# A change to a kernel

A Trainium2 kernel in raw Bass. Each change is traced through the code before it is run; then its result is given, and at the end why.

## The inputs

From the reference program:

~~~python
D_MODEL = 1024
BATCH = 1
SEQ = 512
DEPTH = 2
GRID_W = 64
CTX_LEN = 256
HEAD_DIM = 64
A_HEADS = 8
A_KV_HEADS = 2
B_HEADS = 8
WIN_R = 8
WIN_C = 16
C_HEADS = 4
C_DK = 128
C_DV = 128
CONV_K = 5
CHUNK = 64
Q_BLOCK = 128
D_FF = 4 * D_MODEL
N_BRANCH = 3
ROPE_BASE = 10000.0
EPS = 1e-6
A_Q = A_HEADS * HEAD_DIM
A_KV = A_KV_HEADS * HEAD_DIM
B_W = B_HEADS * HEAD_DIM
C_K = C_HEADS * C_DK
C_V = C_HEADS * C_DV
BRANCH_W = A_Q
IN_SPLITS = (A_Q, A_KV, A_KV, B_W, B_W, B_W, 2 * C_K + C_V, C_V, 2 * C_HEADS, 2 * C_HEADS, N_BRANCH * D_MODEL)
IN_OFFSETS = [int(o) for o in np.cumsum(IN_SPLITS)[:-1]]
N_IN = sum(IN_SPLITS)
F32 = jnp.float32
kernel_name = 'hybrid_dit_gqa_natten_gdelta'
_drawn_inputs = setup_inputs
def setup_inputs(seed: int = 0) -> dict:
    key = jax.random.key(seed)
    ks = jax.random.split(key, 24)
    def nrm(k, shape, scale):
        return scale * jax.random.normal(k, shape, F32)
    def gain(k, shape):
        return 1.0 + 0.02 * jax.random.normal(k, shape, F32)
    dt = jnp.exp(jax.random.uniform(ks[10], (DEPTH, 2, C_HEADS), F32, math.log(1e-3), math.log(1e-1)))
    return {
        'x': nrm(ks[0], (BATCH, SEQ, D_MODEL), 1.0),
        'c': nrm(ks[1], (BATCH, D_MODEL), 1.0),
        'ctx': nrm(ks[2], (BATCH, CTX_LEN, D_MODEL), 1.0),
        'c_ctx': nrm(ks[3], (D_MODEL,), 1.0),
        'w_mod': nrm(ks[4], (DEPTH, D_MODEL, 6 * D_MODEL), 0.5 * D_MODEL ** -0.5),
        'b_mod': nrm(ks[5], (DEPTH, 6 * D_MODEL), 0.01),
        'norm_mix': gain(ks[6], (DEPTH, D_MODEL)),
        'w_in': nrm(ks[7], (DEPTH, D_MODEL, N_IN), D_MODEL ** -0.5),
        'q_norm_a': gain(ks[8], (DEPTH, HEAD_DIM)),
        'k_norm_a': gain(ks[9], (DEPTH, HEAD_DIM)),
        'rpb_b': nrm(ks[11], (DEPTH, B_HEADS, 2 * WIN_R - 1, 2 * WIN_C - 1), 0.1),
        'conv_c': nrm(ks[12], (DEPTH, CONV_K, 2 * C_K + C_V), CONV_K ** -0.5),
        'a_log_c': jnp.log(jax.random.uniform(ks[13], (DEPTH, 2, C_HEADS), F32, 1.0, 16.0)),
        'dt_bias_c': dt + jnp.log(-jnp.expm1(-dt)),
        'o_norm_c': gain(ks[14], (DEPTH, C_DV)),
        'w_branch': nrm(ks[15], (DEPTH, N_BRANCH, BRANCH_W, D_MODEL), BRANCH_W ** -0.5),
        'w_out': nrm(ks[16], (DEPTH, D_MODEL, D_MODEL), D_MODEL ** -0.5),
        'norm_ffn': gain(ks[17], (DEPTH, D_MODEL)),
        'w_ffn1': nrm(ks[18], (DEPTH, D_MODEL, D_FF), D_MODEL ** -0.5),
        'w_ffn2': nrm(ks[19], (DEPTH, D_FF, D_MODEL), D_FF ** -0.5),
        'norm_final': gain(ks[20], (D_MODEL,)),
    }
def setup_inputs(seed=0):
    import zlib
    import numpy as np
    out = dict(_drawn_inputs(seed))
    spreads = {}
    factors = {'b_mod': 2.698,
     'norm_mix': 8.0,
     'q_norm_a': 8.0,
     'k_norm_a': 8.0,
     'rpb_b': 23.861,
     'o_norm_c': 8.0,
     'norm_ffn': 4.414,
     'norm_final': 8.768}
    for name, (base, spread) in spreads.items():
        noise = np.random.default_rng([zlib.crc32(name.encode()), seed]).standard_normal(out[name].shape)
        drawn = base * np.exp(spread * noise) if base else spread * noise
        out[name] = jnp.asarray(drawn.astype(out[name].dtype))
    for name, factor in factors.items():
        out[name] = (out[name] * factor).astype(out[name].dtype)
    return out
~~~

## The kernel

This version passes the check below. Parts that the changes do not touch are left out, as marked.

~~~python
from contextlib import ExitStack
import numpy as np
import concourse.bass as bass
from concourse import mybir
F32 = mybir.dt.float32
F32R = mybir.dt.float32r
ALU = mybir.AluOpType
ACT = mybir.ActivationFunctionType
AX = mybir.AxisListType
P = 128
D = 1024
KC = D // P
LAT, CTX = 512, 256
TOK = LAT + CTX
TT, LT = TOK // P, LAT // P
DEPTH = 2
# ... lines 17 to 21 left out
FF = 4 * D
EPS = 1e-6
NEG = -1e30
SCALE = HD ** -0.5
O_QA, O_KA, O_VA, O_QB, O_KB, O_VB, O_QKV, O_Z, O_BETA, O_A, O_GATE = (
# ... lines 27 to 33 stand in the diff
    int(v) for v in np.cumsum([0, P, P, P, P, P, P, 4 * HALF, HALF, LAT, LAT]))
C_N = C_MASK + 3 * 32
R_BMOD, R_MIX, R_FFN, R_CONV, R_ONORM, R_QN, R_KN, R_FIN = 0, 48, 56, 64, 124, 125, 126, 127
def constants():
# ... lines 38 to 54 left out
    pair = (i % HD) // 2
# ... lines 56 to 71 left out
    def mark(self, *key, by=1):
        self.n += by
        self.book[(self.name,) + key] = self.n
        return self.sem, by
    def at(self, *key):
        if self.book["final"]:
            return self.sem, self.book[(self.name,) + key]
        return self.sem, 1
def program(nc, a, out, x_store, skew, bias_rows, z_store, book):
    book["final"] = book.get("final", False)
    with ExitStack() as ctx:
# ... lines 83 to 94 left out
        pcols = sb("pcols", [P, 2, P])
# ... lines 96 to 98 left out
        small = sb("small", [P, 64])
        eps = sb("eps", [P, 2])
# ... lines 101 to 103 left out
        R = sb("R", [P, RN])
# ... lines 105 to 112 left out
        def r(at, *shape):
            n = int(np.prod(shape))
            v = R[:, at:at + n]
            if len(shape) == 2:
                v = v.rearrange("p (a b) -> p a b", a=shape[0])
            if len(shape) == 3:
                v = v.rearrange("p (a b c) -> p a b c", a=shape[0], b=shape[1])
            return v
        ident, ones, blk, rot = (cst[:, c:c + P] for c in (C_ID, C_ONE, C_BLK, C_ROT))
        oC, oA, oB = r(0, 4, TOK), r(3072, 4, TOK), r(6144, 4, TOK)
        S0 = 9216
        N0 = 4 * GF * TOK
# ... lines 125 to 131 stand in the diff
        qdbuf = [[r(U0 + 5120 * d + 512 * b, 2, 4, HALF) for d in range(2)] for b in range(2)]
        kbuf, vnbuf, vbbuf = ([r(U0 + 5120 * d + at, 4, P) for d in range(2)] for at in (1024, 2048, 4608))
        cdbuf = [r(U0 + 5120 * d + 1536, 2, 4, HALF) for d in range(2)]
        rbuf, wbuf, pbuf, p2buf, tbuf, t2buf, xbuf, aqbuf = (
# ... lines 136 to 166 left out
        prow = sb("prow", [P, P])
# ... lines 168 to 173 left out
        NG = FF // P // GF
# ... lines 175 to 179 left out
        def square_home(k):
            return sq_n[:, k // 6, :] if k in (0, 6) else ht[:, k % 3, :]
# ... lines 182 to 195 left out
        params_in, cond_in, consts_in = sig("params_in"), sig("cond_in"), sig("consts_in")
# ... lines 197 to 201 left out
        act_done, dve_done, pool_done, pe_done = sig("act_done"), sig("dve_done"), sig("pool_done"), sig("pe_done")
        abc_in, out_done, skewed, z_saved, z_back = (sig(n) for n in ("abc_in", "out_done", "skewed", "z_saved", "z_back"))
# ... lines 204 to 206 left out
        def take(pe, *key):
            n = turn["n"]
            turn["n"] += 1
            book[("ps",) + key] = n
            if n >= 4:
                pe.wait_ge(ps_free[n % 4], 2 * (n // 4))
            return PS[n % 4]
        def full(*key):
            n = book.get(("ps",) + key, 0) if book["final"] else 0
            return ps_full[n % 4], n // 4 + 1
        def filled(*key):
            return ps_full[book[("ps",) + key] % 4], 1
        def pair(*key):
            return PS[book.get(("ps",) + key, 0) % 4]
        def free(*key, by=2):
            return ps_free[book.get(("ps",) + key, 0) % 4], by
        def read(*key):
            n = book.get(("ps",) + key, 0) if book["final"] else 0
            return ps_free[n % 4], 2 * (n // 4 + 1)
# ... lines 226 to 313 left out
        def _(pe):
            turn["n"] = 0
            mm, tr = nc.tensor.matmul, nc.tensor.transpose
# ... lines 317 to 467 left out
            def norm(l, which, ntok):
                ps = take(pe, "ss", l, which)
                for k in (KC - 3, KC - 2, KC - 1):
                    pe.wait_ge(*(dve_done.at("sum", l, which, k) if k == KC - 3 else act_done.at("sq", l, which, k)))
                    sq = sq_n[:, 0, :] if k == KC - 3 else square_home(k)
                    for t0, t1 in ((0, LAT), (LAT, TOK))[:1 if ntok == LAT else 2]:
                        last = mm(ps[:, t0:t1], ones, sq[:, t0:t1], start=(k == KC - 3), stop=(k == KC - 1))
                last.then_inc(*filled("ss", l, which))
            pe.wait_ge(*consts_in.at())
            for l in range(DEPTH):
# ... lines 478 to 484 left out
                if l == 0:
                    def params(ll):
# ... lines 487 to 549 left out
                for s in range(TT):
                    turned = None
                    for i in range(5):
# ... lines 553 to 560 left out
                        for d in range(2):
# ... lines 562 to 564 left out
                            halves(take(pe, "X", l, s, d, i), dst, xbuf[d]).then_inc(*filled("X", l, s, d, i))
# ... lines 566 to 573 left out
                    for d in range(2):
                        pe.wait_ge(*pool_done.at("kbe", l, s, d))
# ... lines 576 to 582 left out
                        last.then_inc(*filled("kcd", l, s, d))
# ... lines 584 to 586 left out
                    for c in range(2):
# ... lines 588 to 593 left out
                        for d in range(2):
                            pe.wait_ge(*pool_done.at("vb", l, s, d))
# ... lines 596 to 606 left out
                        ins.then_inc(*filled("vn", l, n))
# ... lines 608 to 610 left out
                        if out_wanted:
                            for d in range(2):
                                pe.wait_ge(*pool_done.at("qd", l, s, d))
# ... lines 614 to 622 left out
                        for d in range(2):
                            pe.wait_ge(*pool_done.at("kd", l, s, d))
                        for h in range(C_H):
                            for d in range(2):
                                ins = mm(so[d][:, h * P:h * P + P], kbuf[d][rows[d], h, :], vnbuf[d][rows[d], h, :],
                                         start=True, stop=True)
                                if h == C_H - 1:
                                    ins.then_inc(*(pe_done.mark("S", l, n, d, 0) if out_wanted else filled("so", l, n, d)))
                        if c == 1 and s + 1 < TT:
                            delta_turned(l, s + 1)
                        if out_wanted:
                            for d in range(2):
                                pe.wait_ge(*pool_done.at("AQ", l, s, d))
                            for h in range(C_H):
                                for d in range(2):
                                    ins = mm(o[d][:, h * P:h * P + P], aqbuf[d][rows[d], h, :], vnbuf[d][rows[d], h, :],
                                             start=False, stop=(h == C_H - 1))
                                    if h == C_H - 1:
                                        ins.then_inc(*filled("so", l, n, d))
# ... lines 642 to 644 left out
                for t in range(TT if l == 0 else LT):
# ... lines 646 to 649 left out
                    last.then_inc(*filled("oT", l, t))
                pe.wait_ge(*read("oT", l, (TT if l == 0 else LT) - 1))
# ... lines 652 to 657 left out
                for j in range(6):
                    n = TOK if (l == 0 or j >= 4) else LAT
                    pe.wait_ge(*act_done.at("asq", l, j))
                    ps = take(pe, "ass", l, j)
                    for t0, t1 in ((0, LAT), (LAT, TOK))[:1 if n == LAT else 2]:
                        last = mm(ps[:, t0:t1], blk, asq[:, t0:t1], start=True, stop=True)
                    last.then_inc(*filled("ass", l, j))
                    b_project(l, 2 * j)
                    pe.wait_ge(*dve_done.at("qkn", l, j))
                    ps = take(pe, "rot", l, j)
                    mm(ps[:, 0:LAT], rot, qk[:, j, 0:LAT], start=True, stop=True).then_inc(*filled("rot", l, j))
# ... lines 669 to 672 left out
                nt = TOK if l == 0 else LAT
                for x in range(24):
                    project(("gate", l, x), weights(pe, l, "gate", x), nt)
                    slot_read(l, "gate", x, "gate", l, x)
                    n = branches[x // 8]
                    project(("br", l, x), weights(pe, l, "br", x), nt, rhs=(ohi[n], olo[n]), kn=4,
                            ready=(lambda k: dve_done.at("olo", l, n, k)) if x % 8 == 0 else None)
                    slot_read(l, "br", x, "br", l, x)
                for i in range(8):
# ... lines 682 to 687 stand in the diff
                        for i in range(GF * g, GF * g + GF):
                            project(("ff1", l, i), weights(pe, l, "ff1", i), nt,
                                    ready=(lambda k: dve_done.at("h", l, "ffn", k)) if i == 0 else None)
                            slot_read(l, "ff1", i, "ff1", l, i)
                    if g:
                        b = (g - 1) % 2
                        pe.wait_ge(*dve_done.at("flo", l, GF * g - 1))
                        for i in range(4):
                            w = weights(pe, l, "ff2", 4 * (g - 1) + i)
                            for u in range(2):
# ... lines 698 to 712 stand in the diff
            return ((0, LAT, 0), (LAT, TOK, 1))[:1 if n == LAT else 2]
        def attention_scalar(eng, l):
            work = att_pairs(l)
            for p in range(len(work) + 2):
                if p < len(work):
                    br, hp, t = work[p]
                    n = key_tiles(br, t) * P
                    for u in range(2):
# ... lines 721 to 726 left out
                        nc.scalar.activation(prob[br][p % 2][:, u, 0:n], score_ps(l, p)[u][:, 0:n], ACT.Exp,
                                             bias=stat[:, sl, 0:1], accum_out=stat[:, sl, 1:2])\
                            .then_inc(*act_done.mark("exp", l, p, u))
                if p >= 2:
                    eng.wait_ge(*pe_done.at("O", l, p - 2))
                    nc.scalar.activation(orec[:, :], PS[3][:, 512 + P:512 + 2 * P], ACT.Copy)\
# ... lines 733 to 748 left out
        def _(sp):
            sp.dma_start(cst[:, :], a["consts"]).then_inc(*consts_in.mark(by=16))
            for t in range(TT):
                src = a["x"][0, t * P:t * P + P, :] if t < LT else a["ctx"][0, (t - LT) * P:(t - LT) * P + P, :]
                sp.dma_start(r(S0 + 1024 * t, 1024), src).then_inc(*x_in[t].mark(by=16))
            for n, (l, name, i, kn, pieces, _) in enumerate(slots):
                if (l, name, i) == (0, "qa", 0):
                    sp.wait_ge(*full("z", 0, 3))
                    for m, (lm, im) in enumerate(late):
                        if m >= 2 * NSPL:
                            lb, ib = late[m - 2 * NSPL]
                            cb, kk = divmod(ib, 4)
                            sp.wait_ge(*(pe_done.at("mod", lb, cb, kk) if kk < 3 else full("mod", lb, cb)))
                        sp.dma_start(late_home(m), mod_slot(lm, im)[4][0][2])\
                            .then_inc(*late_in[m % (2 * NSPL)].mark(m, by=16))
                if n >= NRAW:
                    before = slots[n - NRAW][:3]
                    if slots[n - NRAW][5]:
                        sp.wait_ge(*pool_done.at("wlo", *before))
                    elif before[1] == "mod":
                        cb, kk = divmod(before[2], 4)
                        sp.wait_ge(*(pe_done.at("mod", before[0], cb, kk) if kk < 3 else full("mod", before[0], cb)))
                    else:
                        sp.wait_ge(*full(*book.get(("last",) + before, ("x", 0))))
                for c0, cn, src in pieces:
                    sp.dma_start(slot_view(wring, n % NRAW, l, name, i)[:, :, c0:c0 + cn], src)\
                        .then_inc(w_full[n % NRAW], 16)
                if n == NRAW - 1:
                    for i in range(NRAW, 16, 2):
# ... lines 778 to 800 stand in the diff
                if l == 0 and which == "mix":
# ... lines 802 to 813 stand in the diff
                        act.wait_ge(*dve_done.at("scaled", l, which, k))
                        for t0, t1, c in spans(ntok):
                            A(hh[:, k, t0:t1], ht[:, k % 3, t0:t1], ACT.Identity, bias=modcs[:, l, 24 * w + k, c:c + 1])\
                                .then_inc(*act_done.mark("hhi", l, which, k))
                    else:
                        act.wait_ge(*dve_done.at("scaled", l, which, k))
                        for t0, t1, c in spans(ntok):
                            A(ht[:, k % 3, t0:t1], ht[:, k % 3, t0:t1], ACT.Identity, scale=gains[:, l, w, k, c:c + 1],
                              bias=modcs[:, l, 24 * w + k, c:c + 1]).then_inc(*act_done.mark("aff", l, which, k))
                        act.wait_ge(*act_done.at("aff", l, which, k))
                        A(hh[:, k, 0:ntok], ht[:, k % 3, 0:ntok], ACT.Copy).then_inc(*act_done.mark("hhi", l, which, k))
            sent = [0]
            def high(l, name, i=0, ahead=2, cap=None):
                last = where[l, name, i][2] + ahead
                last = min(last, len(order) - 1 if cap is None else where[cap][2])
                while sent[0] <= last:
# ... lines 830 to 835 left out
                    A(slot_view(wh, n % NSPL, *slot), w, ACT.Copy).then_inc(*act_done.mark("whi", *slot))
# ... lines 837 to 842 left out
            for l in range(DEPTH):
                nt = TOK if l == 0 else LAT
                if l == 0:
                    for t in range(TT):
# ... lines 847 to 852 stand in the diff
                def decays(l):
                    act.wait_ge(*full("ba", l))
                    A(bg[:, :, 0:8], pair("ba", l)[:, 0:96].rearrange("p (t n) -> p t n", t=TT)[:, :, 0:8], ACT.Sigmoid)\
                        .then_inc(*free("ba", l, by=1))
                    act.wait_ge(*dve_done.at("absa", l))
                    A(gtmp[:, :, :], gtmp[:, :, :], ACT.Exp, scale=-1.0).then_inc(*act_done.mark("expa", l))
# ... lines 859 to 862 left out
                def silu_gate(l, m):
                    high(l, "z", m, cap=(l, "z", 3))
                    act.wait_ge(*full("z", l, m))
                    A(z_early[:, m, 0:nt], pair("z", l, m)[:, 0:nt], ACT.Silu).then_inc(*free("z", l, m))
                act.wait_ge(*dve_done.at("craw0", l))
                for p in range(15):
                    if p < 12:
# ... lines 870 to 875 left out
                        if conv_cols(l, j) == LAT:
                            A(craw[:, j % 2, 2:2 + LAT], ps[:, 0:LAT], ACT.Copy).then_inc(*free("c", l, j))
                        else:
                            A(craw[:, j % 2, 2:2 + LAT], ps[:, 0:LAT], ACT.Copy).then_inc(*free("c", l, j, by=1))
                            A(craw[:, j % 2, LAT + 6:TOK + 6], ps[:, LAT:TOK], ACT.Copy).then_inc(*free("c", l, j, by=1))
# ... lines 881 to 890 left out
                    if p == 1:
                        act.wait_ge(*full("baT", l))
                        A(baT[0:16, :], pair("baT", l)[0:16, 0:TOK], ACT.Copy).then_inc(*free("baT", l))
# ... lines 894 to 916 left out
                act.dma_start(z_store[:, :, 0:nt], z_early[:, :, 0:nt]).then_inc(*z_saved.mark(l, by=16))
# ... lines 918 to 923 left out
                def delta_decays(l, s, d):
# ... lines 925 to 927 left out
                    A(flat(wbuf[d]), flat(wbuf[d]), ACT.Exp, scale=-1.0).then_inc(*act_done.mark("W", l, s, d))
# ... lines 929 to 978 left out
                for j in range(6):
# ... lines 980 to 982 left out
                    A(qk[:, j, 0:n], pair("qk", l, j)[:, 0:n], ACT.Copy).then_inc(*free("qk", l, j))
# ... lines 984 to 989 left out
                A(vraw[:, 0, :], pair("vaT", l)[:, 0:TOK], ACT.Copy).then_inc(*free("vaT", l))
                act.wait_ge(*full("va", l))
                A(flat(va), pair("va", l)[:, 0:TOK], ACT.Copy).then_inc(*free("va", l))
                act.wait_ge(*read("va", l))
                def head_square(l, j):
# ... lines 995 to 997 left out
                    A(asq[:, 0:n], qk[:, j, 0:n], ACT.Square).then_inc(*act_done.mark("asq", l, j))
                head_square(l, 0)
                for j in range(6):
                    n = TOK if j >= 4 else nt
                    act.wait_ge(*full("ass", l, j))
                    A(arr[:, 0:n], pair("ass", l, j)[:, 0:n], ACT.Sqrt, scale=1.0 if j < 4 else 1.0 / HD,
                      bias=eps[:, 1:2] if j < 4 else eps[:, 0:1])\
                        .then_inc(*free("ass", l, j))
                    for x in (2 * j, 2 * j + 1):
# ... lines 1007 to 1020 left out
                        else:
# ... lines 1022 to 1024 left out
                            A(windowed(vraw[:, m % 2, 0:LAT]),
                              pair("vbT", l, m)[:, 0:LAT].rearrange("p (r g c) -> p r g c", r=8, g=8), ACT.Copy)\
                                .then_inc(*free("vbT", l, m, by=1))
                            A(vraw[:, m % 2, LAT:TOK], pair("vbT", l, m)[:, LAT:TOK], ACT.Copy)\
                                .then_inc(*free("vbT", l, m, by=1))
                attention_scalar(act, l)
                def branch_high(l, n, k):
                    A(ohi[n][:, k, 0:nt], (oA, oB, oC)[n][:, k, 0:nt], ACT.Copy).then_inc(*act_done.mark("ohi", l, n, k))
# ... lines 1033 to 1035 left out
                for x in range(24):
# ... lines 1037 to 1040 left out
                    A(gsig[:, x % 2, 0:nt], pair("gate", l, x)[:, 0:nt], ACT.Sigmoid).then_inc(*free("gate", l, x))
                    if 1 <= x < 9:
                        branch_high(l, (x - 1) // 4, (x - 1) % 4)
                for k in range(KC):
                    act.wait_ge(*full("gate", l, 23))
                    act.wait_ge(*dve_done.at("merge", l, 16 + k))
# ... lines 1047 to 1052 stand in the diff
                    act.wait_ge(*full("ff1", l, j))
                    if j >= 2:
                        act.wait_ge(*dve_done.at("flo", l, j - 2))
                    else:
                        act.wait_ge(*dve_done.at("h", l, "ffn", KC - 1))
                    f = ftmp[:, j % 2, 0:nt]
                    A(f, pair("ff1", l, j)[:, 0:nt], ACT.Relu).then_inc(*free("ff1", l, j))
                    act.wait_ge(*dve_done.at("fsq", l, j))
                    A(fh[:, j // GF % 2, j % GF, 0:nt], f, ACT.Copy).then_inc(*act_done.mark("fhi", l, j))
# ... lines 1062 to 1073 stand in the diff
            def square_sum(l, which, ntok, k):
                dve.wait_ge(*act_done.at("sq", l, which, k))
                dve.wait_ge(*(dve_done.at("sum", l, which, k - 1) if k > 1 else act_done.at("sq", l, which, 0)))
                V.tensor_tensor(sq_n[:, 0, 0:ntok], sq_n[:, 0, 0:ntok], square_home(k)[:, 0:ntok], ALU.add)\
                    .then_inc(*dve_done.mark("sum", l, which, k))
            def inverse_root(l, which, ntok):
                dve.wait_ge(*read("ss", l, which))
                V.reciprocal(rs_n[:, 0:ntok], rs_n[:, 0:ntok]).then_inc(*dve_done.mark("rs", l, which))
            def norm(l, which, ntok):
# ... lines 1083 to 1096 stand in the diff
                    if k < KC and k >= 3:
                        dve.wait_ge(*dve_done.at("h", l, which, k - 3))
                    if k < KC and k % 2:
                        V.tensor_tensor(ht[:, k % 3, 0:ntok], xT[:, k, 0:ntok], rs_n[:, 0:ntok], ALU.mult)\
                            .then_inc(*dve_done.mark("scaled", l, which, k))
                    elif k < KC:
                        for t0, t1, c in spans(ntok):
                            V.scalar_tensor_tensor(out=ht[:, k % 3, t0:t1], in0=xT[:, k, t0:t1],
                                                   scalar=gains[:, l, w, k, c:c + 1], in1=rs_n[:, t0:t1],
                                                   op0=ALU.mult, op1=ALU.mult).then_inc(*dve_done.mark("scaled", l, which, k))
                    if k:
                        m = k - 1
                        dve.wait_ge(*act_done.at("hhi", l, which, m))
                        if m % 2 == 0:
                            for t0, t1, c in spans(ntok):
                                V.scalar_tensor_tensor(out=hl[:, m, t0:t1], in0=ht[:, m % 3, t0:t1],
                                                       scalar=modcs[:, l, 24 * w + m, c:c + 1],
                                                       in1=hh[:, m, t0:t1].bitcast(F32), op0=ALU.add, op1=ALU.subtract)\
                                    .then_inc(*dve_done.mark("h", l, which, m))
                        else:
                            V.tensor_tensor(hl[:, m, 0:ntok], ht[:, m % 3, 0:ntok], hh[:, m, 0:ntok].bitcast(F32),
                                            ALU.subtract).then_inc(*dve_done.mark("h", l, which, m))
            def attention(l):
                work = att_pairs(l)
                for p in range(len(work) + 2):
                    if p < len(work):
# ... lines 1123 to 1125 left out
                        for u in range(2):
                            ps, sl = score_ps(l, p)[u], 2 * (p % 4) + u
                            if br == "B" and t < LT:
                                h = 2 * hp + u
                                dve.wait_ge(*pool_done.at("E", l, h))
                                V.tensor_tensor(ps[:, 0:256], ps[:, 0:256], ebias[:, h % 4, (1, 0, 0, 2)[t], :], ALU.add)\
                                    .then_inc(*dve_done.mark("bias", l, p, u))
                                dve.wait_ge(*dve_done.at("bias", l, p, u))
                            V.tensor_reduce(stat[:, sl, 0:1], ps[:, 0:n], AX.X, ALU.max, negate=True)\
                                .then_inc(*dve_done.mark("max", l, p, u))
                    if 1 <= p <= len(work):
                        sums = stat[:, 2 * ((p - 1) % 4):2 * ((p - 1) % 4) + 2, 1:2]
                        dve.wait_ge(*act_done.at("exp", l, p - 1, 1))
                        V.reciprocal(sums, sums).then_inc(*dve_done.mark("rsum", l, p - 1))
                    if p >= 2:
# ... lines 1141 to 1147 left out
                        V.tensor_tensor(o, ps, inv, ALU.mult).then_inc(*dve_done.mark("o", l, p - 2))
# ... lines 1149 to 1167 left out
            def low(l, j):
                nt = TOK if l == 0 else LAT
# ... lines 1170 to 1173 left out
            def norm_gain(l, w):
                dve.wait_ge(*read("modT", l, 6 * w + 3))
                V.scalar_tensor_tensor(out=gains[:, l, w, :, :], in0=modcs[:, l, 24 * w + 8:24 * w + 16, :], scalar=1.0,
                                       in1=along(pcols[:, l, R_MIX + 8 * w:R_MIX + 8 * w + 8], 2),
                                       op0=ALU.add, op1=ALU.mult).then_inc(*dve_done.mark("gain", l, w))
            V.memset(eps[:, 0:1], EPS)
            V.memset(eps[:, 1:2], HD * EPS).then_inc(*dve_done.mark("eps"))
            V.memset(ccol[:, :, :], 0.0).then_inc(*dve_done.mark("ccol0"))
            for l in range(DEPTH):
                nt = TOK if l == 0 else LAT
                pcol, modc = pcols[:, l, :], modcs[:, l, :, :]
                if l == 0:
                    def params(ll):
                        dve.wait_ge(*full("params", ll))
                        V.tensor_copy(pcols[:, ll, :], pair("params", ll)[:, 0:P]).then_inc(*free("params", ll))
                        dve.wait_ge(*read("params", ll))
# ... lines 1190 to 1199 left out
                def decays(l):
# ... lines 1201 to 1206 left out
                    V.scalar_tensor_tensor(out=gtmp[:, :, :], in0=gt[:, :, :], scalar=-1.0, in1=gt[:, :, :],
                                           op0=ALU.mult, op1=ALU.max).then_inc(*dve_done.mark("absa", l))
# ... lines 1209 to 1278 left out
                    V.tensor_tensor(flat(pbuf[d]), pair("G", l, s)[:, 512 * d:512 * d + 256], flat(wbuf[d]), ALU.mult)\
# ... lines 1280 to 1282 left out
                    V.tensor_tensor(pbuf[d], pbuf[d], p2buf[d], ALU.mult).then_inc(*dve_done.mark("A", l, s, d))
# ... lines 1284 to 1295 left out
                for s in range(TT):
# ... lines 1297 to 1317 left out
                    for c in range(2):
# ... lines 1319 to 1323 left out
                        for d in range(2):
                            dve.wait_ge(*(pe_done.at("S", l, n, d, 0) if out_wanted else full("so", l, n, d)))
                            dve.wait_ge(*pool_done.at("Sdec", l, n, d))
# ... lines 1327 to 1347 left out
                dve.wait_ge(*pool_done.at("osq", l))
# ... lines 1349 to 1351 left out
                V.reciprocal(small[:, 32:32 + 4 * to], small[:, 0:4 * to]).then_inc(*dve_done.mark("orr", l))
                dve.wait_ge(*dve_done.at("orr", l))
                ov = Otok[:, 0:to, :].rearrange("p t (h n) -> p (t h) n", h=C_H)
                V.tensor_tensor(ov, ov, along(small[:, 32:32 + 4 * to]), ALU.mult).then_inc(*dve_done.mark("onrm", l))
                for t in range(to):
# ... lines 1357 to 1359 left out
                    V.scalar_tensor_tensor(out=oC[:, :, t * P:t * P + P],
                                           in0=pair("oT", l, t)[:, 0:512].rearrange("p (h n) -> p h n", h=C_H),
                                           scalar=pcol[:, R_ONORM:R_ONORM + 1], in1=siluz[:, :, t * P:t * P + P],
                                           op0=ALU.mult, op1=ALU.mult).then_inc(*free("oT", l, t))
                for j in range(6):
                    n = TOK if j >= 4 else nt
                    dve.wait_ge(*read("ass", l, j))
                    V.reciprocal(arr[:, 0:n], arr[:, 0:n]).then_inc(*dve_done.mark("arr", l, j))
                    dve.wait_ge(*dve_done.at("arr", l, j))
                    g = pcol[:, (R_QN if j < 4 else R_KN):(R_QN if j < 4 else R_KN) + 1]
                    V.scalar_tensor_tensor(out=qk[:, j, 0:n], in0=qk[:, j, 0:n], scalar=g, in1=arr[:, 0:n],
                                           op0=ALU.mult, op1=ALU.mult).then_inc(*dve_done.mark("qkn", l, j))
# ... lines 1372 to 1374 left out
                    dve.wait_ge(*pool_done.at("cos", l, j))
# ... lines 1376 to 1398 left out
                for x in range(24):
# ... lines 1400 to 1405 left out
                    g, acc = gsig[:, x % 2, 0:nt], mT[:, dc, 0:nt]
                    V.tensor_tensor(g if n else acc, pair("br", l, x)[:, 0:nt], g, ALU.mult).then_inc(*free("br", l, x))
# ... lines 1408 to 1410 left out
                    else:
                        V.memset(small[:, 63:64], 0.0).then_inc(*dve_done.mark("merge", l, x))
# ... lines 1413 to 1416 left out
                def residual(key, j, gate):
                    dve.wait_ge(*full(*key))
                    sp_ = spans(nt)
                    for t0, t1, c in sp_:
                        V.scalar_tensor_tensor(out=xT[:, j, t0:t1], in0=pair(*key)[:, t0:t1],
                                               scalar=modc[:, gate + j, c:c + 1], in1=xT[:, j, t0:t1],
                                               op0=ALU.mult, op1=ALU.add).then_inc(*free(*key, by=2 // len(sp_)))
                dve.wait_ge(*x_back.at(l))
                for j in range(KC):
# ... lines 1426 to 1431 stand in the diff
                        for j in range(GF * g, GF * g + GF):
                            f = ftmp[:, j % 2, 0:nt]
                            dve.wait_ge(*read("ff1", l, j))
                            V.tensor_tensor(f, f, f, ALU.mult).then_inc(*dve_done.mark("fsq", l, j))
# ... lines 1436 to 1438 left out
                    if g:
                        for j in range(KC):
                            if g > 1:
                                dve.wait_ge(*read("ff2", l, g - 2, j))
                            residual(("ff2", l, g - 1, j), j, 40)
# ... lines 1444 to 1452 stand in the diff
            crow = a["conv_c"]
            for c, n in enumerate(("c", "c_ctx")):
                v = a[n][0] if n == "c" else a[n]
                pool.dma_start(craw_c[:, c, :], v.rearrange("(p k) -> p k", k=KC)).then_inc(*cond_in.mark(by=16))
            def params(l):
                if l:
                    pool.wait_ge(*full("params", l - 1))
                rows = lambda v: v.rearrange("(k p) -> k p", p=P)
                one = lambda v: v.rearrange("(a n) -> a n", a=1)
                if l == DEPTH:
                    return [(prow[0:KC, :], rows(a["norm_final"]))]
                out_ = [(prow[R_BMOD:R_BMOD + 48, :], rows(a["b_mod"][l])),
                        (prow[R_MIX:R_MIX + KC, :], rows(a["norm_mix"][l])),
                        (prow[R_FFN:R_FFN + KC, :], rows(a["norm_ffn"][l]))]
                for q in range(CONV):
                    out_.append((prow[R_CONV + 12 * q:R_CONV + 12 * q + 12, :], rows(crow[l, q])))
                out_.append((prow[R_ONORM:R_ONORM + 1, :], one(a["o_norm_c"][l])))
                for row, name in ((R_QN, "q_norm_a"), (R_KN, "k_norm_a")):
                    for u in range(2):
                        out_.append((prow[row:row + 1, u * HD:u * HD + HD], one(a[name][l])))
                out_.append((prow[R_FIN:R_FIN + 1, :], rows(a["norm_final"])[0:1, :]))
                return out_
            def load_params(l):
                for dst, src in params(l):
                    pool.dma_start(dst, src).then_inc(*params_in.mark(l, by=16))
            def split(l, name, i=0):
                w = raw_weights(pool, l, name, i)
                n = where[l, name, i][2]
                pool.wait_ge(*act_done.at("whi", l, name, i))
# ... lines 1482 to 1492 stand in the diff
                nt = TOK if l == 0 else LAT
                if l:
                    pool.wait_ge(*dve_done.at("g", l - 1))
# ... lines 1496 to 1498 left out
                if l == 0:
                    load_params(DEPTH)
                for p in range(2):
                    split(l, "c", c_order[p])
                pool.wait_ge(*dve_done.at("scaled", l, "mix", KC - 1))
# ... lines 1504 to 1520 left out
                def delta_masks(l, s, d):
# ... lines 1522 to 1528 left out
                    G.tensor_tensor(rbuf[d], over_heads(masks[m_cum[d]]), along(gt[:, t, 4 * d:4 * d + 4], HALF), ALU.mult)\
                        .then_inc(*pool_done.mark("R", l, s, d))
                def delta_betas(l, s, d):
# ... lines 1532 to 1534 left out
                    G.tensor_tensor(p2buf[d], over_heads(masks[m_strict[d]]), along(nbeta[:, t, 4 * d:4 * d + 4], HALF),
                                    ALU.mult).then_inc(*pool_done.mark("MB", l, s, d))
                def delta_queries(l, s, d):
                    t = tiles[d][s]
                    pool.wait_ge(*read("bc", l, s, d))
                    G.tensor_tensor(qdbuf[s % 2][d], qT[:, :, t * P:t * P + P].rearrange("p h (c n) -> p c h n", c=2),
                                    qdbuf[s % 2][d], ALU.mult).then_inc(*pool_done.mark("qd", l, s, d))
                    pool.wait_ge(*read("Q", l, s))
                    pool.wait_ge(*act_done.at("W", l, s, d))
                    G.tensor_tensor(aqbuf[d], aqbuf[d], wbuf[d], ALU.mult).then_inc(*pool_done.mark("QW", l, s, d))
                    pool.wait_ge(*pool_done.at("QW", l, s, d))
                    G.tensor_tensor(aqbuf[d], aqbuf[d], over_heads(masks[m_aq[d]]), ALU.mult)\
                        .then_inc(*pool_done.mark("AQ", l, s, d))
                def delta_keys(l, s, d):
# ... lines 1549 to 1556 left out
                    G.tensor_tensor(kbuf[d], ktok[:, t, :].rearrange("p (h n) -> p h n", h=C_H),
                                    along(gex[:, t, 0, 4 * d:4 * d + 4]), ALU.mult)\
                        .then_inc(*pool_done.mark("kbe", l, s, d))
                    G.tensor_tensor(vbbuf[d], vtok[:, t, :].rearrange("p (h n) -> p h n", h=C_H),
                                    along(bg[:, t, 4 * d:4 * d + 4]), ALU.mult).then_inc(*pool_done.mark("vb", l, s, d))
                def state_decay(l, s, c):
                    for d in range(2):
# ... lines 1564 to 1569 left out
                        G.tensor_tensor(state[:, (n + 1) % 2, 4 * d:4 * d + 4, :], state[:, n % 2, 4 * d:4 * d + 4, :],
                                        along(gex[:, t, 2 + cc, 4 * d:4 * d + 4]), ALU.mult)\
                            .then_inc(*pool_done.mark("Sdec", l, n, d))
# ... lines 1573 to 1576 left out
                for s in range(TT):
# ... lines 1578 to 1586 left out
                    for d in range(2):
# ... lines 1588 to 1590 left out
                        G.tensor_tensor(kbuf[d], ktok[:, t, :].rearrange("p (h n) -> p h n", h=C_H),
                                        along(gex[:, t, 1, 4 * d:4 * d + 4]), ALU.mult)\
                            .then_inc(*pool_done.mark("kd", l, s, d))
# ... lines 1594 to 1604 left out
                pool.dma_start(siluz[:, :, 0:nt], z_store[:, :, 0:nt]).then_inc(*z_back.mark(l, by=16))
# ... lines 1606 to 1608 left out
                G.tensor_tensor(osq[:, 0:to, :], Otok[:, 0:to, :], Otok[:, 0:to, :], ALU.mult)\
                    .then_inc(*pool_done.mark("osq", l))
# ... lines 1611 to 1616 left out
                for j in range(6):
# ... lines 1618 to 1620 left out
                    G.tensor_tensor(rtmp[:, 1, :], qk[:, j, 0:LAT], cst[:, C_COS:C_COS + LAT], ALU.mult)\
                        .then_inc(*pool_done.mark("cos", l, j))
# ... lines 1623 to 1629 left out
                def bias_load(h):
                    if h >= 2:
                        pool.wait_ge(*pool_done.at("E", l, h - 2))
# ... lines 1633 to 1635 left out
                def bias(h):
                    pool.wait_ge(*e_in[h % 2].at(l, h))
                    if h >= 4:
                        pool.wait_ge(*dve_done.at("bias", l, na + per * (h // 2 - 2) + LT - 1, h % 2))
# ... lines 1640 to 1645 left out
                    ins.then_inc(*pool_done.mark("E", l, h))
                pool.wait_ge(*skewed.at("rows"))
                for p in range(len(work)):
                    br, hp, t = work[p]
                    if p == na - 1:
                        pool.wait_ge(*pe_done.at("S", l, na - 1))
                        G.memset(ebias[:, :, 1, 192:256], NEG)
                        G.memset(ebias[:, :, 2, 0:64], NEG)
                        G.memset(eraw[:, :, :, :], 0.0).then_inc(*pool_done.mark("eraw0", l))
                        pool.wait_ge(*pool_done.at("eraw0", l))
                        for h in range(2):
                            bias_load(h)
                        for h in range(2):
                            bias(h)
                    if br == "B" and hp < 3 and t in (0, 1):
                        bias_load(2 * hp + 2 + t)
                    if br == "B" and hp < 3 and t in (2, 3):
                        bias(2 * hp + t)
# ... lines 1664 to 1673 left out
                for g in range(NG + 1):
                    if g < NG:
                        for i in range(max(GF * g, 2), GF * g + GF):
                            split(l, "ff1", i)
# ... lines 1678 to 1684 stand in the diff
    a = {k: nc.dram_tensor(f"in_{k}", v.shape, F32, kind="ExternalInput").ap() for k, v in arrays.items()}
    out = nc.dram_tensor("out_0", (1, LAT, D), F32, kind="ExternalOutput").ap()
    x_store = nc.dram_tensor("x_store", (P, KC * TOK), F32, kind="Internal").ap()
    skew = nc.dram_tensor("skew", (DEPTH, B_H, 8, 2 * WIN_R - 1, 24), F32, kind="Internal").ap()
    z_store = nc.dram_tensor("z_store", (P, 4, TOK), F32, kind="Internal").ap()
    bias_rows = nc.dram_tensor("bias_rows", (DEPTH, B_H, 64, 8, 24), F32, kind="Internal").ap()
# ... lines 1691 to 1703 left out
~~~

## The check

Each version is built for the chip and then run in the instruction-level simulator with its race detector on. The run must end, and the outputs must be finite and agree with the reference within bounds. A version can fail by a data race, a semaphore race, a deadlock, NaN or inf, wrong values, a read of memory that it has not written, or a refusal by the build. The simulator fills memory that was never written with NaN and refuses most reads of bytes that still belong to an earlier tile.

## Change 1, to the kernel above

~~~diff
--- before.py
+++ after.py
@@ -27,7 +27,6 @@
     int(v) for v in np.cumsum([0, 512, 128, 128, 512, 512, 512, 1536, 512, 8, 8]))
 SLOT = KC * P
 NRAW, NSPL = 3, 3
-FIN_POOL = (1, 3, 5)
 GF = 4
 HALF = P // 2
 C_ID, C_ONE, C_BLK, C_ROT, C_UI, C_LI, C_TRI, C_IDH, C_COS, C_SIN, C_MASK = (
@@ -125,7 +124,7 @@
         sq_n, rs_n, ht = r(N0, 2, TOK), r(N0 + 2 * TOK, TOK), r(N0 + 3 * TOK, 3, TOK)
         ftmp = r(N0, 2, TOK)
         xT = r(XT0, KC, TOK)
-        fin_T = r(0, KC, TOK)
+        fin_T = r(16896, KC, LAT)
         qT, kT = r(0, 4, TOK), r(3072, 4, TOK)
         ktok, vtok, Otok = r(6144, TT, 512), r(9216, TT, 512), r(12288, TT, 512)
         U0 = 15360
@@ -682,6 +681,10 @@
                     project(("out", l, i), weights(pe, l, "out", i), nt,
                             ready=(lambda k: dve_done.at("mlo", l, k)) if i == 0 else None)
                     slot_read(l, "out", i, "out", l, i)
+                if l == DEPTH - 1:
+                    pe.wait_ge(*params_in.at(DEPTH))
+                    ps = take(pe, "params", DEPTH)
+                    tr(ps[:, 0:KC], prow[0:KC, :], ident[0:KC, 0:KC]).then_inc(*filled("params", DEPTH))
                 norm(l, "ffn", nt)
                 for g in range(NG + 1):
                     if g < NG:
@@ -698,15 +701,19 @@
                                 project(("ff2", l, g - 1, 2 * i + u), w, nt, rhs=(fh[:, b, :, :], fl[:, b, :, :]),
                                         kn=GF, m0=u * P)
                             slot_read(l, "ff2", 4 * (g - 1) + i, "ff2", l, g - 1, 2 * i + 1)
-            pe.wait_ge(*params_in.at(DEPTH))
-            ps = take(pe, "params", DEPTH)
-            tr(ps[:, 0:KC], prow[0:KC, :], ident[0:KC, 0:KC]).then_inc(*filled("params", DEPTH))
-            norm(DEPTH, "fin", LAT)
-            pe.wait_ge(*act_done.at("fin", FIN_POOL[-1]))
-            pe.wait_ge(*dve_done.at("fin", KC - 1))
+            ps = take(pe, "ss", DEPTH, "fin")
+            for k in (KC - 3, KC - 2, KC - 1):
+                pe.wait_ge(*(dve_done if k == KC - 3 else act_done).at("sum" if k == KC - 3 else "sq", DEPTH, "fin", k))
+                sq = sq_n[:, 0, :] if k == KC - 3 else square_home(k)
+                for t in range(LT):
+                    last = mm(ps[:, t:t + 1], sq[:, t * P:t * P + P], ones[:, 0:1], start=(k == KC - 3 and t == 0),
+                              stop=(k == KC - 1 and t == LT - 1))
+            last.then_inc(*filled("ss", DEPTH, "fin"))
             for t in range(LT):
                 ps = take(pe, "fin", t)
                 for k in range(KC):
+                    if t == 0:
+                        pe.wait_ge(*dve_done.at("fin", k))
                     last = tr(ps[:, k * P:k * P + P], fin_T[:, k, t * P:t * P + P], ident)
                 last.then_inc(*filled("fin", t))
         def spans(n):
@@ -778,23 +785,22 @@
                         sp.dma_start(mod_home(i), mod_slot(0, i)[4][0][2]).then_inc(*mod_in[i].mark(by=16))
             for t in range(LT):
                 sp.wait_ge(*read("fin", t))
-                sp.dma_start(out[0, t * P:t * P + P, :], r(16384 + 1024 * t, 1024)).then_inc(*out_done.mark(t, by=16))
+                sp.dma_start(out[0, t * P:t * P + P, :], r(1024 * t, 1024)).then_inc(*out_done.mark(t, by=16))
             sp.wait_ge(*out_done.at(LT - 1))
         @block.scalar
         def _(act):
             A = nc.scalar.activation
+            def square(l, which, ntok, k):
+                if l == 0 and which == "mix":
+                    act.wait_ge(*read("x", TT - 1))
+                else:
+                    act.wait_ge(*(read("out", l, k) if which == "ffn" else read("ff2", l - 1, NG - 1, k)))
+                if k in (4, 5, 7):
+                    act.wait_ge(*dve_done.at("sum", l, which, k - 3))
+                A(square_home(k)[:, 0:ntok], xT[:, k, 0:ntok], ACT.Square).then_inc(*act_done.mark("sq", l, which, k))
             def norm(l, which, ntok):
                 act.wait_ge(*dve_done.at("eps"))
                 A(small[:, 62:63], eps[:, 0:1], ACT.Sqrt)
-                for k in range(KC):
-                    if l == 0 and which == "mix":
-                        if k == 0:
-                            act.wait_ge(*read("x", TT - 1))
-                    else:
-                        act.wait_ge(*(read("out", l, k) if which == "ffn" else read("ff2", l - 1, NG - 1, k)))
-                    if k in (4, 5, 7):
-                        act.wait_ge(*dve_done.at("sum", l, which, k - 3))
-                    A(square_home(k)[:, 0:ntok], xT[:, k, 0:ntok], ACT.Square).then_inc(*act_done.mark("sq", l, which, k))
                 act.wait_ge(*full("ss", l, which))
                 A(rs_n[:, 0:ntok], pair("ss", l, which)[:, 0:ntok], ACT.Sqrt, scale=1.0 / D, bias=eps[:, 0:1])\
                     .then_inc(*free("ss", l, which))
@@ -802,12 +808,6 @@
                     high(l, "c", c_order[0], ahead=1)
                 if which == "ffn" or l == 0:
                     act.wait_ge(*dve_done.at("gain", l, int(which == "ffn")))
-                if which == "fin":
-                    for k in FIN_POOL:
-                        act.wait_ge(*pool_done.at("hx", l, which, k))
-                        A(fin_T[:, k, 0:ntok], ht[:, k % 3, 0:ntok], ACT.Copy, scale=pcols[:, 0, k:k + 1])\
-                            .then_inc(*act_done.mark("fin", k))
-                    return
                 w = int(which == "ffn")
                 for k in range(KC):
                     if k % 2 == 0:
@@ -847,6 +847,8 @@
                         act.wait_ge(*full("x", t))
                         A(xT[:, :, t * P:t * P + P], pair("x", t)[:, :].rearrange("p (k n) -> p k n", k=KC), ACT.Copy)\
                             .then_inc(*free("x", t))
+                    for k in range(KC):
+                        square(0, "mix", TOK, k)
                 else:
                     high(l, "c", c_order[0], ahead=1)
                 norm(l, "mix", TOK)
@@ -1047,6 +1049,9 @@
                     A(hh[:, k, 0:nt], mT[:, k, 0:nt], ACT.Copy).then_inc(*act_done.mark("mhi", l, k))
                 for i in range(8):
                     high(l, "out", i)
+                    if i:
+                        square(l, "ffn", nt, i - 1)
+                square(l, "ffn", nt, KC - 1)
                 norm(l, "ffn", nt)
                 for j in range(FF // P):
                     high(l, "ff1", j)
@@ -1062,12 +1067,23 @@
                     if j % GF == GF - 1 and j >= GF:
                         for i in range(4):
                             high(l, "ff2", j + 1 - 2 * GF + i)
+                following = (1, "mix", TOK) if l == 0 else (DEPTH, "fin", LAT)
                 for i in range(4):
                     high(l, "ff2", FF // P - GF + i)
-            norm(DEPTH, "fin", LAT)
-            for t in range(LT):
+                    if i:
+                        square(*following, 2 * i - 2)
+                        square(*following, 2 * i - 1)
+                square(*following, KC - 2)
+                square(*following, KC - 1)
+            A(small[:, 62:63], eps[:, 0:1], ACT.Sqrt)
+            act.wait_ge(*full("ss", DEPTH, "fin"))
+            A(small[:, 40:40 + LT], pair("ss", DEPTH, "fin")[:, 0:LT], ACT.Sqrt, scale=1.0 / D, bias=eps[:, 0:1])\
+                .then_inc(*free("ss", DEPTH, "fin"))
+            act.wait_ge(*dve_done.at("rs", DEPTH, "fin"))
+            for t in range(0, LT, 2):
                 act.wait_ge(*full("fin", t))
-                A(r(16384 + 1024 * t, 1024), pair("fin", t)[:, :], ACT.Copy).then_inc(*free("fin", t))
+                A(r(1024 * t, 1024), pair("fin", t)[:, :], ACT.Copy, scale=small[:, 44 + t:45 + t])\
+                    .then_inc(*free("fin", t))
         @block.vector
         def _(dve):
             V = nc.vector
@@ -1083,14 +1099,6 @@
                 if (l, which) != (0, "mix"):
                     inverse_root(l, which, ntok)
                 dve.wait_ge(*dve_done.at("rs", l, which))
-                if which == "fin":
-                    dve.wait_ge(*read("params", DEPTH))
-                    for k in range(KC):
-                        if k not in FIN_POOL:
-                            V.scalar_tensor_tensor(out=fin_T[:, k, 0:ntok], in0=xT[:, k, 0:ntok], scalar=pcols[:, 0, k:k + 1],
-                                                   in1=rs_n[:, 0:ntok], op0=ALU.mult, op1=ALU.mult)\
-                                .then_inc(*dve_done.mark("fin", k))
-                    return
                 w = int(which == "ffn")
                 dve.wait_ge(*dve_done.at("gain", l, w))
                 for k in range(KC + 1):
@@ -1426,6 +1434,10 @@
                     residual(("out", l, j), j, 16)
                     if 2 <= j < KC - 1:
                         square_sum(l, "ffn", nt, j - 1)
+                if l == DEPTH - 1:
+                    dve.wait_ge(*full("params", DEPTH))
+                    V.tensor_copy(pcols[:, 0, 0:KC], pair("params", DEPTH)[:, 0:KC]).then_inc(*free("params", DEPTH))
+                    dve.wait_ge(*read("params", DEPTH))
                 norm(l, "ffn", nt)
                 for g in range(NG + 1):
                     if g < NG:
@@ -1444,9 +1456,17 @@
                             if g == NG and 2 <= j < KC - 1:
                                 after = (1, "mix", TOK) if l == 0 else (DEPTH, "fin", LAT)
                                 square_sum(*after, j - 1)
-            dve.wait_ge(*full("params", DEPTH))
-            V.tensor_copy(pcols[:, 0, 0:KC], pair("params", DEPTH)[:, 0:KC]).then_inc(*free("params", DEPTH))
-            norm(DEPTH, "fin", LAT)
+                            if l == DEPTH - 1 and g == NG:
+                                dve.wait_ge(*read("ff2", l, g - 1, j))
+                                V.tensor_scalar(fin_T[:, j, 0:LAT], xT[:, j, 0:LAT], pcols[:, 0, j:j + 1], None, ALU.mult)\
+                                    .then_inc(*dve_done.mark("fin", j))
+            dve.wait_ge(*read("ss", DEPTH, "fin"))
+            V.reciprocal(small[:, 44:44 + LT], small[:, 40:40 + LT]).then_inc(*dve_done.mark("rs", DEPTH, "fin"))
+            dve.wait_ge(*dve_done.at("rs", DEPTH, "fin"))
+            for t in range(1, LT, 2):
+                dve.wait_ge(*full("fin", t))
+                V.tensor_scalar(r(1024 * t, 1024), pair("fin", t)[:, :], small[:, 44 + t:45 + t], None, ALU.mult)\
+                    .then_inc(*free("fin", t))
         @block.gpsimd
         def _(pool):
             G = nc.gpsimd
@@ -1482,11 +1502,6 @@
                 G.tensor_tensor(slot_view(wl, n % NSPL, l, name, i), w,
                                 slot_view(wh, n % NSPL, l, name, i).bitcast(F32), ALU.subtract)\
                     .then_inc(*pool_done.mark("wlo", l, name, i))
-            def normed(l, which, ntok, ks):
-                pool.wait_ge(*dve_done.at("rs", l, which))
-                for k in ks:
-                    G.tensor_tensor(ht[:, k % 3, 0:ntok], xT[:, k, 0:ntok], rs_n[:, 0:ntok], ALU.mult)\
-                        .then_inc(*pool_done.mark("hx", l, which, k))
             for l in range(DEPTH):
                 load_params(l)
             for l in range(DEPTH):
@@ -1678,7 +1693,6 @@
                     if g:
                         for i in range(4):
                             split(l, "ff2", 4 * (g - 1) + i)
-            normed(DEPTH, "fin", LAT, FIN_POOL)
 _INS = ["x", "c", "ctx", "c_ctx", "w_mod", "b_mod", "norm_mix", "w_in", "q_norm_a", "k_norm_a", "rpb_b", "conv_c",
         "a_log_c", "dt_bias_c", "o_norm_c", "w_branch", "w_out", "norm_ffn", "w_ffn1", "w_ffn2", "norm_final"]
 def build(nc, arrays, book):
~~~

### Trace

1. The hunks in order.
- `FIN_POOL` goes.
- `fin_T` moves from `r(0, KC, TOK)` to `r(16896, KC, LAT)`, columns 16896 to 20991 of `R`.
- PE: the transpose of `norm_final` moves ahead of layer 1's ffn norm, with a `take` of its own.
- PE: the final sum becomes one column per token tile, with `sq` stationary and `ones[:, 0:1]` moving; `fin` transposes wait per k on `dve_done`.
- SP: output rows come from `r(1024 * t, 1024)`.
- ACT: `square` is split out of `norm` and called after the x copies, between the `high("out")` calls and between the last `high("ff2")` calls.
- ACT: the tail puts a root in `small[:, 40:44]` and evacuates even t with scale `small[:, 44+t]`.
- DVE: the `fin` branch goes, the `pcols` copy moves, `fin_T` is written inside the last residual loop, and the tail does the reciprocal and the odd t.
- Pool: `normed` goes.

2. Squares inside the out phase. Can `high` and `square` block each other? With NSPL = 3 and `ahead=2`, the trip i sends slot out i+2, which reuses the slot of out i-1. PE's out i-1 needs the PSUM pair of out i-5, freed by DVE's residual i-5. DVE reaches that after at most sum i-7, needing square i-7, and ACT has by then issued squares through i-2. First trips: i = 0 has no square; i = 1 has square 0, waiting on `read("out", l, 0)`, whose weights are already sent. Middle: square 4 follows `high` at i = 5 and waits on sum 1, which DVE issues at j = 2. Last: square 7 waits on sum 4, issued at j = 5. No cycle.

3. Square homes. 0 is `sq_n[:, 0]`, 1 to 5 are `ht` 1, 2, 0, 1, 2, then 6 is `sq_n[:, 1]` and 7 is `ht` 1. Reuses at 4, 5 and 7 are covered by `if k in (4, 5, 7)` with sums 1, 2 and 4. Could earlier starts hit older contents of 12288 to 16895? Square 0 waits on out 0, which PE issues after all `br` matmuls and after `mlo` for every k; matmuls complete in program order by the Trainium skill's TensorE page, so branch operands and `mT` are finished. `hh` and `hl`, still read by out 1 to 7, cannot share that range, since `ftmp` and `ht` are live beside them in the passing code. Closed.

4. Squares at the end of a layer. FF//P = 32, GF = 4, NG = 8. `high` sends ff2 28 to 31, and squares 0,1 then 2,3 then 4,5 follow at i = 1, 2, 3, with 6 and 7 after. Slot 28+i yields outputs 2i and 2i+1, so squares 2i-2 and 2i-1 come from the previous slot. At i = 3 the reuse needs outputs 4 and 5, which need only the pairs of outputs 0 and 1, freed before DVE first waits for a square at j = 2. `ftmp` shares `sq_n`: `read("ff2", l, NG-1, 0)` is behind PE's `dve_done.at("flo", l, GF * g - 1)`, so the last use, j = 31, is over. The keys agree: (1, "mix") and (DEPTH, "fin") on both ACT and DVE, and `l - 1` names the right layer.

5. Layer 0 mix: squares precede the eps wait but use no eps, and each waits on `read("x", TT - 1)` as k = 0 did. Nothing moves ahead of the xT copies. Closed.

6. Parameters. `load_params(DEPTH)` runs in layer 0, and `params_in.at(DEPTH)` guards `prow`. The turn order is out 0 to 7, params, ss. Params needs the pair of out 4 and ss that of out 5, both freed by residuals that DVE finishes before it waits for `full("params", DEPTH)`. DVE frees params with 2 before `norm`. `pcols[:, 0, 0:8]` is layer 0's b_mod, and layer 1 takes `pcols[:, l, :]`. The copy is followed by a wait on `read("params", DEPTH)`, so the scalar pointer is not read stale.

7. The column sum. Only k = 5, t = 0 has `start=True`. By the Trainium skill's PSUM page this clears the whole 2 KiB bank over the quadrants written; M = 128 covers all four. So t = 1, 2, 3 at k = 5 find clear bits and overwrite, and k = 6 and 7 add. The output is [token, 1], the sum over the 128 partitions of `sq`; sum 5 contains squares 0 to 5, so all eight are counted once. Closed.

8. The tail. ACT reads `ps[:, 0:4]`, fully written, into `small[:, 40:44]` and frees 2. DVE waits on `read("ss", ...)`, writes 44:48 and marks `rs`; ACT and DVE each wait on it before the pointer use. Earlier use of `small[:, 32:48]` belongs to `orr`, long before. The output is x·gain transposed, times one factor per token partition, which is the right algebra. fin 0 to 3 follow ss: the first three take pairs of ff2 5, 6, 7, and fin 3 takes ss's pair, which ACT frees without needing fin 3. ACT takes t = 0, 2 and DVE t = 1, 3, each with the default increment of 2, and SP's `read("fin", t)` meets the full count. No PSUM pair has two readers.

9. Output home 0 to 4095 lies over `fh`. Each writer waits on `full("fin", t)`, behind every ff2 matmul in PE order. `flo`, the other reader, is before those. Closed.

10. `fin_T` while ff2 still runs. `fh` and `fl` fill 0 to 12287, the norm buffers 12288 to 16895: 12288 + 1536 + 768 + 2304 = 16896, exactly the new start, so these stay clear. Does it meet `hh` or `hl`? PE's ff1 reads end before ff2 of the last group, which DVE waited for through `residual`, so even an overlap would be ordered.

11. Does it meet `xT`? At j = 0 no wait on `sq` stands before the `tensor_scalar`, and later columns are still to be updated, so an overlap would be a race or wrong values. `XT0` stands in a left-out line, as does `RN`; nothing printed places `xT` below 20992. The width LAT and the start at the end of `ht` suggest a gap was measured, but this cannot be closed by a line.

12. Within the loop, `dve.wait_ge(*read("ff2", l, g - 1, j))` orders the residual before the `xT` read. `nt` is LAT, so one span frees 2. PE waits on `fin` k at t = 0 for all eight columns; later t follow in PE order. ACT's square of the same column only reads `xT`. The fp32 SBUF operands and the `[P, 1]` pointer are legal on VectorE.

13. No printed line gives a fault. The riskiest access is the early `fin_T` write at 16896: its clearance from `fh`, `fl` and `ht` is closed by `ht = r(N0 + 3 * TOK, 3, TOK)`, from `hh` by PE order, and from `xT` only by the unseen `XT0`. The forecast is a pass, with a data race through `xT` as the main alternative.

Verdict before the run: it passes the check (chance of passing: 77 in 100).

### Result

The version passed the check.

## Why change 1 passed

A near version failed with a data race:

~~~text
RaceCondition: Single-core race (core 0)
WRITE(R) without proper synchronization with prior op READ(fh_51) which is PE instruction #18313, but this WRITE is only synchronized with PE instructions through #18300.
Prior Instruction I-21243 :  PE Matmult wait:S[ps_free1]>=458 out=[dt.float32@ps1_set:[[1024, 128], [1, 512]]] in=[dt.float32r@fh_51_set+3072:[[6144, 128], [1, 512]], dt.float32r@wh_49_set+2048:[[3072, 128], [1, 128]]] start_tensor_calc=True stop_tensor_calc=False tile_size=(128, 128) tile_position=(0, 0) 
[cut]
~~~

From that version to this one:

~~~diff
--- before.py
+++ after.py
@@ -125,5 +125,5 @@
         ftmp = r(N0, 2, TOK)
         xT = r(XT0, KC, TOK)
-        fin_T = r(0, KC, TOK)
+        fin_T = r(16896, KC, LAT)
         qT, kT = r(0, 4, TOK), r(3072, 4, TOK)
         ktok, vtok, Otok = r(6144, TT, 512), r(9216, TT, 512), r(12288, TT, 512)
@@ -786,5 +786,5 @@
             for t in range(LT):
                 sp.wait_ge(*read("fin", t))
-                sp.dma_start(out[0, t * P:t * P + P, :], r(16384 + 1024 * t, 1024)).then_inc(*out_done.mark(t, by=16))
+                sp.dma_start(out[0, t * P:t * P + P, :], r(1024 * t, 1024)).then_inc(*out_done.mark(t, by=16))
             sp.wait_ge(*out_done.at(LT - 1))
         @block.scalar
@@ -1083,5 +1083,5 @@
             for t in range(0, LT, 2):
                 act.wait_ge(*full("fin", t))
-                A(r(16384 + 1024 * t, 1024), pair("fin", t)[:, :], ACT.Copy, scale=small[:, 44 + t:45 + t])\
+                A(r(1024 * t, 1024), pair("fin", t)[:, :], ACT.Copy, scale=small[:, 44 + t:45 + t])\
                     .then_inc(*free("fin", t))
         @block.vector
@@ -1459,5 +1459,4 @@
                             if l == DEPTH - 1 and g == NG:
                                 dve.wait_ge(*read("ff2", l, g - 1, j))
-                                dve.wait_ge(*full("ff2", l, NG - 1, 0))
                                 V.tensor_scalar(fin_T[:, j, 0:LAT], xT[:, j, 0:LAT], pcols[:, 0, j:j + 1], None, ALU.mult)\
                                     .then_inc(*dve_done.mark("fin", j))
@@ -1467,5 +1466,5 @@
             for t in range(1, LT, 2):
                 dve.wait_ge(*full("fin", t))
-                V.tensor_scalar(r(16384 + 1024 * t, 1024), pair("fin", t)[:, :], small[:, 44 + t:45 + t], None, ALU.mult)\
+                V.tensor_scalar(r(1024 * t, 1024), pair("fin", t)[:, :], small[:, 44 + t:45 + t], None, ALU.mult)\
                     .then_inc(*free("fin", t))
         @block.gpsimd
~~~

The place most likely to break is the `fin_T` write inside the last residual loop, issued while PE still multiplies from `fh`. The line that keeps it right is `fin_T = r(16896, KC, LAT)`. The norm buffers end at 12288 + 1536 + 768 + 2304 = 16896, so column 0 starts where `ht` stops.

The near version kept `fin_T = r(0, KC, TOK)` and tried a wait, `dve.wait_ge(*full("ff2", l, NG - 1, 0))`. That covers no output after 0, and the residual of trip j none after j, while later outputs still read `fh`. The message says so: a WRITE(R) ordered after PE through #18300 meets a READ of `fh_51`, PE #18313, at offset 3072 of a 6144-wide tensor. At g = 8, `b = (g - 1) % 2` is 1, and the second half of `fh` starts at 4 × 768 = 3072. If `fh` starts at column 0, column 4 of the old `fin_T` starts there too. The writer is cut from the message; it is likely the `V.tensor_scalar`.

The output rows now use columns 0 to 4095, but each waits on `full("fin", t)`, after every ff2 matmul in PE order. The deciding rule, that a write must be ordered after an earlier read of the same bytes, is the message's.

On a chip. No chip run of this version is shown, and a pass in the simulator leaves that open.

The trace in hindsight. Step 10 decided it, with step 9 for the output rows: it placed `fin_T` at exactly 16896, past every buffer that ff2 still reads. Its "`fh` and `fl` fill 0 to 12287" rested on left-out lines, as an inference from `N0 = 4 * GF * TOK` = 12288; the message's 6144-wide `fh_51` fits it. Step 11 left open whether `xT` or the end of `R` meets columns 16896 to 20991, since `XT0` and `RN` are not printed. The pass in the simulator settles that doubt for the checker. The turn orders in steps 2, 4, 6 and 8 recount correctly, subject to left-out lines of `high`.

To carry over. When a write is moved earlier, into a loop where PE still reads an overlaid buffer, check its columns against every operand of the matmuls still to come; a wait on the first output does not cover the reads of later outputs.
